# A change to a kernel

A Trainium2 kernel in Tile for eight cores. Each change is traced through the code before it is run; then its result is given, and at the end why.

## The inputs

From the reference program:

~~~python
D_MODEL = 1024
BATCH = 1
SEQ = 1024
DEPTH = 1
CHUNK = 64
LEFT_CHUNKS = 8
BAND = LEFT_CHUNKS + 1
N_MEM = 256
D_MIX = D_MODEL
ATT_HEADS = 8
ATT_HEAD_DIM = 64
D_ATT = ATT_HEADS * ATT_HEAD_DIM
CONV_GROUPS = 8
CONV_GROUP_DIM = 64
D_CONV = CONV_GROUPS * CONV_GROUP_DIM
CONV_W = 3
MAX_REL = 256
N_REL = 2 * MAX_REL + 1
D_IN_PROJ = 3 * D_ATT + 3 * D_CONV
X_HEADS = 4
X_HEAD_DIM = 128
D_X = X_HEADS * X_HEAD_DIM
N_EXPERTS = 32
TOP_K = 4
D_FF = D_MODEL
SWIGLU_LIMIT = 7.0
SWIGLU_ALPHA = 1.702
EXPERT_BLOCK = 128
EPS = 1e-6
NEG_INF = -1e30
kernel_name = "hybrid_chunk_attn_shortconv_memxattn_moe"
_drawn_inputs = setup_float32
def setup_float32(seed: int = 0) -> dict:
    key = jax.random.key(0)
    ks = jax.random.split(key, 26)
    f32 = jnp.float32
    def nrm(k, shape, scale):
        return jax.random.normal(k, shape, f32) * scale
    def gain(k, shape):
        return 1.0 + 0.1 * jax.random.normal(k, shape, f32)
    L = DEPTH
    return {
        "x": nrm(ks[0], (BATCH, SEQ, D_MODEL), 1.0),
        "mem": nrm(ks[1], (BATCH, N_MEM, D_MODEL), 1.0),
        "norm_mix_g": gain(ks[2], (L, D_MODEL)),
        "w_in": nrm(ks[3], (L, D_MODEL, D_IN_PROJ), D_MODEL ** -0.5),
        "q_norm_g": gain(ks[4], (L, ATT_HEAD_DIM)),
        "k_norm_g": gain(ks[5], (L, ATT_HEAD_DIM)),
        "rel_bias": nrm(ks[6], (L, ATT_HEADS, N_REL), 0.5),
        "conv_w": nrm(ks[7], (L, CONV_W, D_CONV), 0.5),
        "out_norm_a_g": gain(ks[8], (L, D_ATT)),
        "out_norm_b_g": gain(ks[9], (L, D_CONV)),
        "w_out": nrm(ks[10], (L, D_MIX, D_MODEL), D_MIX ** -0.5),
        "norm_xattn_g": gain(ks[11], (L, D_MODEL)),
        "norm_mem_g": gain(ks[12], (L, D_MODEL)),
        "w_xq": nrm(ks[13], (L, D_MODEL, D_X), D_MODEL ** -0.5),
        "w_xkv": nrm(ks[14], (L, D_MODEL, 2 * D_X), D_MODEL ** -0.5),
        "xq_norm_g": gain(ks[15], (L, X_HEAD_DIM)),
        "xk_norm_g": gain(ks[16], (L, X_HEAD_DIM)),
        "w_xo": nrm(ks[17], (L, D_X, D_MODEL), D_X ** -0.5),
        "norm_ffn_g": gain(ks[18], (L, D_MODEL)),
        "w_router": nrm(ks[19], (L, D_MODEL, N_EXPERTS), D_MODEL ** -0.5),
        "b_router": nrm(ks[20], (L, N_EXPERTS), 0.01),
        "w_gate_up": nrm(ks[21], (L, N_EXPERTS, D_MODEL, 2 * D_FF), D_MODEL ** -0.5),
        "b_gate_up": nrm(ks[22], (L, N_EXPERTS, 2 * D_FF), 0.02),
        "w_down": nrm(ks[23], (L, N_EXPERTS, D_FF, D_MODEL), D_FF ** -0.5),
        "b_down": nrm(ks[24], (L, N_EXPERTS, D_MODEL), 0.02),
    }
def setup_float32(seed=0):
    import zlib
    import numpy as np
    out = dict(_drawn_inputs(seed))
    spreads = {}
    factors = {'b_gate_up': 6.836, 'b_down': 7.877}
    for name, (base, spread) in spreads.items():
        noise = np.random.default_rng([zlib.crc32(name.encode()), seed]).standard_normal(out[name].shape)
        drawn = base * np.exp(spread * noise) if base else spread * noise
        out[name] = __import__('jax').numpy.asarray(drawn.astype(out[name].dtype))
    for name, factor in factors.items():
        out[name] = (out[name] * factor).astype(out[name].dtype)
    return out
def setup_inputs():
    return {k: jnp.asarray(v).astype(jnp.bfloat16) for k, v in setup_float32(0).items()}
~~~

## The kernel

This version passes the check below. Parts that the changes do not touch are left out, as marked.

~~~python
import concourse.bass as bass
from concourse import mybir
from concourse.libnrt import PhysicalAddress, logical_to_physical_core_id
from concourse.replica_groups import get_dma_mask_from_physical
BF = mybir.dt.bfloat16
F32 = mybir.dt.float32
H = mybir.dt.float16
I32 = mybir.dt.int32
U32 = mybir.dt.uint32
ALL = ("core_a", "core_b", "hbm")
A = mybir.AluOpType
AF = mybir.ActivationFunctionType
AX = mybir.AxisListType
GROUPS = [list(range(8))]
EPS = 1e-6
C = 256
NE = 4
def input_shard_spec():
    return {
        "x": (None, ALL, None),
        "rel_bias": (None, ALL, None),
        "conv_w": (None, None, ALL),
        "w_xkv": (None, None, ALL),
        "w_gate_up": (None, ALL, None, None),
        "b_gate_up": (None, ALL, None),
        "w_down": (None, ALL, None, None),
        "b_down": (None, ALL, None),
    }
def kernel(tc, ins, outs):
    nc = tc.nc
    V, S, PE, G = nc.vector, nc.scalar, nc.tensor, nc.gpsimd
# ... lines 32 to 35 left out
    top = stack.enter_context(tc.sbuf_pool(name="top", bufs=1))
    wpool = stack.enter_context(tc.sbuf_pool(name="wpool", bufs=1))
    dr = stack.enter_context(tc.tile_pool(name="dr", bufs=1, space=bass.MemoryType.DRAM))
    p1 = ExitStack()
    a = p1.enter_context(tc.sbuf_pool(name="a", bufs=1))
    b2 = p1.enter_context(tc.sbuf_pool(name="b2", bufs=2))
    ps = p1.enter_context(tc.psum_pool(name="ps", bufs=2))
    R2 = 10
    S.add_instruction(mybir.InstLoadActFuncSet(act_func_set_id=6, name=nc.get_next_instruction_name(), engine=mybir.EngineType.Activation))
    x_own = a.tile([128, 1024], BF, name="x_own")
    nc.sync.dma_start(out=x_own[:], in_=ins["x"][0])
    pid = nc.sync.partition_id()
    w_in_b = a.tile([128, 8, 384], BF, name="w_in_b", tag="w8")
    wi = ins["w_in"][0]
    for slot, g in enumerate((0, 1, 2, 4, 3, 5)):
        nc.sync.dma_start(out=w_in_b[:, :, slot * 64:(slot + 1) * 64],
                          in_=wi[:, bass.ds(pid * 64 + g * 512, 64)].rearrange("(p k) c -> p k c", p=128))
    gm_b = a.tile([128, 2, 8], BF, name="gm_b")
    for i, nm in enumerate(("norm_mix_g", "norm_mem_g")):
        nc.sync.dma_start(out=gm_b[:, i, :], in_=ins[nm][0].rearrange("(p k) -> p k", p=128))
    ones_f = top.tile([128, 128], F32, name="ones_f")
    V.memset(ones_f[:], 1.0)
    ident = top.tile([128, 128], BF, name="ident")
    ident_h = top.tile([128, 128], H, name="ident_h")
    G.affine_select(out=ident_h[:], in_=ones_f[:], pattern=[[-1, 128]], compare_op=A.is_equal, fill=0.0, base=0, channel_multiplier=1)
    G.tensor_copy(ident[:], ident_h[:])
    epst = top.tile([128, 1], F32, name="epst")
    V.memset(epst[:], EPS)
    def rstd(pool, src, scale, name, shape, eps=None, dt=F32, bufs=2):
        t = pool.tile(shape, F32, name=name + "_ln", tag="rs_ln" + str(shape), bufs=1)
        r = pool.tile(shape, dt, name=name + "_rs", tag="rs_rs" + str(shape) + str(dt), bufs=bufs)
        S.activation(t[:], src, AF.Ln, bias=(epst if eps is None else eps)[0:shape[0], :], scale=scale)
        S.activation(r[:], t[:], AF.Exp, scale=-0.5)
        return r
    def transpose_to(dst, src_t, evac, tag="tp"):
        tp = ps.tile([128, 8, 128], H, name="tp", tag="tp")
        for k in range(8):
            PE.transpose(tp[:, k, :], src_t[:, k::8], ident_h[:])
        evac(dst, tp)
    junk = a.tile([128, 1024], H, name="junk")
    hT2 = [a.tile([128, 8, 4, 128], H, name=f"hT{i}", tag=f"hTh{i}") for i in range(2)]
    hTo = b2.tile([128, 8, 128], H, name="hTo", tag="r2", bufs=R2)
    ss = a.tile([128, 2], F32, name="ss")
    S.activation(junk[:, 0:512], x_own[:, 0:512], AF.Square, accum_out=ss[:, 0:1])
    V.scalar_tensor_tensor(junk[:, 512:1024], x_own[:, 512:1024], 1.0, x_own[:, 512:1024], A.mult, A.mult, accum_out=ss[:, 1:2])
    ssum = a.tile([128, 1], F32, name="ssum")
    V.tensor_tensor(ssum[:], ss[:, 0:1], ss[:, 1:2], A.add)
    rx = rstd(b2, ssum[:], 1.0 / 1024, "rx", [128, 1])
    xn = b2.tile([128, 1024], H, name="xn", tag="r2", bufs=R2)
    V.tensor_scalar(xn[:], x_own[:], rx[:], None, A.mult)
    for i in range(2):
        tp = ps.tile([128, 8, 128], H, name="tp", tag="tp")
        for k in range(4):
            PE.transpose(tp[:, k, :], xn[:, 4 * i + k::8], ident_h[:])
        (V.tensor_copy if i == 0 else S.copy)(hTo[:, 4 * i:4 * i + 4, :], tp[:, 0:4, :])
    with tc.collective(replica_groups=GROUPS, shared_outs=[hT2[0][:], hT2[1][:]], sems=2) as cc:
        for i in range(2):
# ... lines 93 to 97 left out
    NOSYNC = mybir.DependencyInfo(mybir.DependencyClass.NoSync, mybir.DependencyReason.SCHED_ONLY)
    def later(i):
        tc.add_manual_dep(i.ins, trig.name, NOSYNC, reason="issue order")
    warm = ps.tile([128, 512], F32, name="warm", tag="mm")
    for _ in range(16):
        PE.matmul(warm[:], lhsT=ident_h[:], rhs=xn[:, 0:512], start=True, stop=True)
    anti = top.tile([128, 128], BF, name="anti")
    G.affine_select(out=anti[:], in_=ones_f[:], pattern=[[1, 128]], compare_op=A.is_equal, fill=0.0, base=-127, channel_multiplier=1)
    ustrict = top.tile([128, 128], BF, name="ustrict")
    G.affine_select(out=ustrict[:], in_=ones_f[:], pattern=[[1, 128]], compare_op=A.is_gt, fill=0.0, base=0, channel_multiplier=-1)
    ones_bf = top.tile([128, 128], BF, name="ones_bf")
    V.memset(ones_bf[:], 1.0)
    ones128 = top.tile([128, 128], BF, name="ones128")
    V.memset(ones128[:], 1.0 / 128)
    blk64 = top.tile([128, 128], BF, name="blk64")
# ... lines 113 to 115 left out
    blk512 = top.tile([128, 128], BF, name="blk512")
# ... lines 117 to 119 left out
    epsy = top.tile([128, 1], F32, name="epsy")
    V.memset(epsy[0:64, :], EPS)
    V.memset(epsy[64:128, :], EPS / 4096)
    iota_c = top.tile([128, C], F32, name="iota_c")
    G.iota(iota_c[:], [[1, C]], base=0, channel_multiplier=0, allow_small_or_imprecise_dtypes=True)
    iota_b = top.tile([128, C], BF, name="iota_b")
    G.tensor_copy(iota_b[:], iota_c[:])
    trash = top.tile([128, 2], F32, name="trash")
    G.iota(trash[:], [[128, 2]], base=1024, channel_multiplier=1, allow_small_or_imprecise_dtypes=True)
    info = top.tile([128, 8, NE, 5], BF, name="info")
    G.iota(info[:, :, :, 0], [[0, 8], [0, NE]], base=0, channel_multiplier=1, allow_small_or_imprecise_dtypes=True)
    G.iota(info[:, :, :, 1], [[128, 8], [0, NE]], base=0, channel_multiplier=0, allow_small_or_imprecise_dtypes=True)
    V.memset(info[:, :, :, 2], 1.0)
    scan01 = top.tile([128, NE, 8], F32, name="scan01")
    V.memset(scan01[:], 1.0)
    V.memset(scan01[:, :, 0:1], 0.0)
    def scale_rows(eng, dst, w, g, n):
        for k in range(n):
            eng.tensor_scalar(dst[:, k, :], w[:, k, :], g[:, k:k + 1], None, A.mult)
    ext = nc.dram_tensor("ext_bias", [768], BF)
    nc.sync.dma_start(out=ext[:][0:384].rearrange("(o n) -> o n", o=1), in_=ins["rel_bias"][0][:, 129:513])
    with nc.allow_non_contiguous_dma(reason="tiny"):
        nc.sync.dma_start(out=ext[:][384:768].rearrange("(o n u) -> o n u", o=1, u=1), in_=bass.AP(ins["rel_bias"], 512, [[1, 1], [0, 384], [1, 1]]))
    ms_t = []
    for i in range(2):
        t = b2.tile([128, 1024], BF, name=f"mem{i}", tag="r2", bufs=R2)
        later(G.memset(t[0:1, 0:1], 0.0))
        nc.sync.dma_start(out=t[:], in_=mem[i * 128:(i + 1) * 128, :])
        ms_t.append(t)
    w_xkv_b = b2.tile([128, 8, 128], BF, name="w_xkv_b", tag="r2", bufs=R2)
    later(G.memset(w_xkv_b[0:1, 0, 0:1], 0.0))
    nc.sync.dma_start(out=w_xkv_b[:], in_=ins["w_xkv"][0].rearrange("(p k) c -> p k c", p=128))
    par_b = a.tile([128, 24], BF, name="par_b")
    later(G.memset(par_b[:], 0.0))
    with nc.allow_non_contiguous_dma(reason="tiny"):
        nc.sync.dma_start(out=par_b[0:64, 16:17], in_=ins["q_norm_g"][0].rearrange("(p o) -> p o", o=1))
        nc.sync.dma_start(out=par_b[64:128, 16:17], in_=ins["k_norm_g"][0].rearrange("(p o) -> p o", o=1))
        nc.sync.dma_start(out=par_b[64:128, 19:22], in_=ins["conv_w"][0].rearrange("w c -> c w"))
        nc.sync.dma_start(out=par_b[:, 17:18], in_=ins["xq_norm_g"][0].rearrange("(p o) -> p o", o=1))
        nc.sync.dma_start(out=par_b[:, 18:19], in_=ins["xk_norm_g"][0].rearrange("(p o) -> p o", o=1))
        nc.sync.dma_start(out=par_b[0:64, 8:16], in_=ins["out_norm_a_g"][0].rearrange("(r p) -> p r", p=64))
        nc.sync.dma_start(out=par_b[64:128, 8:16], in_=ins["out_norm_b_g"][0].rearrange("(r p) -> p r", p=64))
    bias = a.tile([128, 5, 128], BF, name="bias")
    later(G.memset(bias[0:1, :, 0:1], 0.0))
    for j in range(5):
        nc.sync.dma_start(out=bias[:, j, :], in_=bass.AP(ext, 512 - 128 * j, [[1, 128], [1, 128]]))
    par = a.tile([128, 24], F32, name="par")
    g_x, g_o, gqk, gxf, cw = par[:, 0:8], par[:, 8:16], par[:, 16:17], par[:, 17:19], par[:, 19:22]
    bguf = top.tile([128, NE, 16], F32, name="bguf")
    def after(dst, src):
        G.tensor_copy(dst, src)
    w_xq_b = a.tile([128, 8, 512], BF, name="w_xq_b", tag="w8")
    wo = ins["w_out"][0].rearrange("(h r p) n -> h p r n", h=2, p=64)
    w_xo = a.tile([128, 4, 1024], BF, name="w_xo", tag="w8b")
    x3 = top.tile([128, 1024], F32, name="x3")
    h3 = top.tile([128, 1024], H, name="h3")
    bdn = top.tile([128, NE, 8], BF, name="bdn")
    NQ = 4
    CW = 1024 // NQ
    zbufs = [dr.tile([1280, CW], BF, name=f"zbuf{i}") for i in range(NQ)]
    hbuf = dr.tile([1024, 1024], H, name="hbuf")
    zero = a.tile([128, 512], BF, name="zero")
    later(G.memset(zero[:], 0.0))
    wgu_t, wdn_t = [None] * NE, [None] * NE
    def after_act(dst, src):
        S.copy(dst, src)
    def load_gu(e, pool, tag, gate=None, after=after, dyn=None, n=8):
        wg = wgu_t[e] if n < 0 else pool.tile([128, 8, 2048], BF, name=f"wgu{e}", tag=tag)
        ks = range(n) if n > 0 else range(8 + n, 8)
        if gate is not None:
            for k in ks:
                after(wg[0:1, k, 0:1], gate)
        if dyn is None:
            src = ins["w_gate_up"][0, e].rearrange("(p k) n -> p k n", p=128)
        else:
            src = ins["w_gate_up"][0, bass.ds(dyn, 1)].rearrange("o (p k) n -> p (o k) n", p=128)
        for k in ks:
            nc.sync.dma_start(out=wg[:, k, :], in_=src[:, k, :])
        wgu_t[e] = wg
        return wg
    def load_dn(e, pool, tag, gate=None, after=after, dyn=None, n=4):
        wd = wdn_t[e] if n < 0 else pool.tile([128, 8, 1024], BF, name=f"wdn{e}", tag=tag)
        ks = range(0, 2 * n, 2) if n > 0 else range(8 + 2 * n, 8, 2)
        if gate is not None:
            for k in ks:
                after(wd[0:1, k, 0:1], gate)
        if dyn is None:
            src = ins["w_down"][0, e].rearrange("(p k) n -> p k n", p=128)
        else:
            src = ins["w_down"][0, bass.ds(dyn, 1)].rearrange("o (p k) n -> p (o k) n", p=128)
        for k in ks:
            nc.sync.dma_start(out=wd[:, k:k + 2, :], in_=src[:, k:k + 2, :])
        wdn_t[e] = wd
        return wd
    gz = a.tile([128, 1], F32, name="gz")
    V.tensor_scalar(gz[:], hTo[:, 7, 0:1], 0.0, None, A.mult)
    gm = a.tile([128, 2, 8], F32, name="gm")
    V.tensor_scalar(gm[:].rearrange("p i k -> p (i k)"), gm_b[:].rearrange("p i k -> p (i k)"), gz[:], None, A.add)
    g_mix, g_mem = gm[:, 0, :], gm[:, 1, :]
    w_in = a.tile([128, 8, 384], H, name="w_in", tag="w6")
    w_xkv = a.tile([128, 8, 128], H, name="w_xkv")
    scale_rows(V, w_in, w_in_b, g_mix, 8)
    mss = a.tile([128, 2], F32, name="mss")
    later(G.memset(bguf[0:1, 0, 0:1], 0.0))
    later(G.memset(w_xq_b[0:1, 0, 0:1], 0.0))
    later(G.memset(w_xo[0:1, 0, 0:1], 0.0))
    nc.sync.dma_start(out=w_xq_b[:], in_=ins["w_xq"][0].rearrange("(p k) c -> p k c", p=128))
    nc.sync.dma_start(out=w_xo[:], in_=ins["w_xo"][0].rearrange("(h p) n -> p h n", p=128))
    g_ffn = a.tile([128, 1024], BF, name="g_ffn")
    later(G.memset(g_ffn[0:1, 0:1], 0.0))
    g_xb = a.tile([128, 1024], BF, name="g_xb")
    later(G.memset(g_xb[0:1, 0:1], 0.0))
    nc.sync.dma_start(out=g_xb[:], in_=bass.AP(ins["norm_xattn_g"], 0, [[0, 128], [1, 1024]]))
    nc.sync.dma_start(out=g_ffn[:], in_=bass.AP(ins["norm_ffn_g"], 0, [[0, 128], [1, 1024]]))
    w_r = a.tile([128, 8, 32], BF, name="w_r")
    later(G.memset(w_r[0:1, 0, 0:1], 0.0))
    nc.sync.dma_start(out=w_r[:], in_=ins["w_router"][0].rearrange("(p k) c -> p k c", p=128))
    b_r = a.tile([128, 32], BF, name="b_r")
    later(G.memset(b_r[0:1, 0:1], 0.0))
    nc.sync.dma_start(out=b_r[:], in_=bass.AP(ins["b_router"], 0, [[0, 128], [1, 32]]))
    G.dma_start(out=bguf[:], in_=ins["b_gate_up"][0].rearrange("e (p c) -> p e c", p=128))
    gk = a.tile([128, 1], F32, name="gk")
    V.tensor_scalar(gk[:], hT2[1][:, 0, 0, 0:1], 0.0, None, A.mult)
    V.tensor_scalar(par[:], par_b[:], gk[:], None, A.add)
    qn = b2.tile([128, 1024], H, name="qn", tag="r2", bufs=R2)
    kn = b2.tile([128, 1024], H, name="kn", tag="r2", bufs=R2)
    vcg = b2.tile([128, 1024], H, name="vcg", tag="r2", bufs=R2)
    bgs = b2.tile([128, 1024], H, name="bgs", tag="r2", bufs=R2)
    u = a.tile([128, 1026], H, name="u")
    cdiag = a.tile([128, 3, 128], H, name="cdiag")
    vtok = b2.tile([128, 8, 128], H, name="vtok", tag="r2", bufs=R2)
    yT = a.tile([128, 1024], H, name="yT")
    AB = [ps.tile([128, 2, 512], F32, name="AB", tag="big") for _ in range(2)]
    Cc = [ps.tile([128, 512], F32, name="Cc", tag="mm") for _ in range(2)]
    def proj(kh, hf, ms=(0, 1, 2)):
        for m in ms:
            dst = {0: AB[hf][:, 0, :], 1: AB[hf][:, 1, :], 2: Cc[hf][:]}[m]
            for k in range(4):
                PE.matmul(dst, lhsT=w_in[:, 4 * kh + k, m * 128:(m + 1) * 128], rhs=hT2[kh][:, 4 * hf:4 * hf + 4, k, :], start=kh == 0 and k == 0, stop=kh == 1 and k == 3, skip_group_check=True)
    HF = [slice(hf * 512, hf * 512 + 512) for hf in range(2)]
    hi = slice(64, 128)
    msqs, rs, hms, sps, pts, pTs, yps = {}, {}, [], {}, {}, {}, {}
    def square(hf):
        sq = b2.tile([128, 512], BF, name="sq", tag="sq")
        S.activation(sq[:], AB[hf][:, 0, :], AF.Square)
        msqs[hf] = sq
    def meansq(hf):
        msq = ps.tile([128, 512], F32, name="msq", tag="tp")
        PE.matmul(msq[:], lhsT=blk64[:], rhs=msqs[hf][:], start=True, stop=True)
        rs[hf] = rstd(b2, msq[:], 1.0, "rqk", [128, 512], bufs=1)
    def evac_b(hf):
        S.copy(bgs[hi, HF[hf]], Cc[hf][0:64, :])
    def evac_v(hf):
        V.tensor_copy(vcg[:, HF[hf]], AB[hf][:, 1, :])
    def evac_u(hf):
        V.scalar_tensor_tensor(u[hi, 2 + hf * 512:514 + hf * 512], Cc[hf][hi, :], 1.0 / 64, vcg[hi, HF[hf]], A.mult, A.mult)
    def evac_qk(hf):
        V.scalar_tensor_tensor(qn[0:64, HF[hf]], AB[hf][0:64, 0, :], gqk[0:64, :], rs[hf][0:64, :], A.mult, A.mult)
        V.scalar_tensor_tensor(kn[0:64, HF[hf]], AB[hf][hi, 0, :], gqk[hi, :], rs[hf][hi, :], A.mult, A.mult)
    def vtr(hf):
        tp = ps.tile([128, 8, 128], H, name="tpv", tag="tp")
        for i in range(4):
            tb = 4 * hf + i
            PE.transpose(tp[:, i, :], vcg[:, tb * 128:(tb + 1) * 128], ident_h[:])
        V.tensor_copy(vtok[:, 4 * hf:4 * hf + 4, 0:64], tp[:, 0:4, 0:64])
    def mem_sq(i):
        S.activation(junk[:], ms_t[i][:], AF.Square, bias=gz[:], accum_out=mss[:, i:i + 1])
    def mem_norm():
        mrs = rstd(b2, mss[:], 1.0 / 1024, "rm", [128, 2])
        for i in range(2):
            hm = b2.tile([128, 1024], H, name="hm", tag="r2", bufs=R2)
            V.tensor_scalar(hm[:], ms_t[i][:], mrs[:, i:i + 1], None, A.mult)
            hms.append(hm)
    def nkj(b):
        nk = min(b, 4) + 1
        return nk, 5 - nk
    def scores(b):
        nk, j0 = nkj(b)
        if b == 1:
            sp = (sps["t"], 512)
        else:
            t = ps.tile([128, 1024], F32, name="sp", tag="big")
            sps["t"] = t
            sp = (t, 0)
        t, o = sp
        sps[b] = sp
        q_b = qn[:, b * 128:(b + 1) * 128]
        at = lambda j, n=1: t[:, o + (j - j0) * 128:o + (j - j0 + n) * 128]
        for j in range(j0, 5):
            first = (j - j0) % 4 == 0
            PE.matmul(at(j), lhsT=bias[:, j, :], rhs=anti[:], start=first, stop=False, skip_group_check=True)
        kb = (b - nk + 1) * 128
        n1 = min(nk, 4)
        PE.matmul(at(j0, n1), lhsT=q_b, rhs=kn[:, kb:kb + n1 * 128], start=False, stop=True, skip_group_check=True)
        if nk == 5:
            PE.matmul(at(4), lhsT=q_b, rhs=kn[:, b * 128:(b + 1) * 128], start=False, stop=True, skip_group_check=True)
    def soft(b):
        nk, j0 = nkj(b)
        t, o = sps[b]
        src = t[:, o:o + nk * 128]
        negm = b2.tile([128, 1], F32, name="negm", tag="negm", bufs=3)
        V.tensor_reduce(negm[:], src, AX.X, A.max, negate=True)
        pt = b2.tile([128, 640], H, name="pt", tag="pt", bufs=3)
        S.activation(pt[:, 0:nk * 128], src, AF.Exp, bias=negm[:])
        pts[b] = pt
    def ptr(b):
        nk, j0 = nkj(b)
        tp = ps.tile([128, 1024], H, name="tpp", tag="tp")
        for j in range(nk):
            PE.transpose(tp[:, j * 128:(j + 1) * 128], pts[b][:, j * 128:(j + 1) * 128], ident_h[:])
        pT = b2.tile([128, 640], H, name="pT", tag="pT")
        V.tensor_copy(pT[:, 0:nk * 128], tp[:, 0:nk * 128])
        pTs[b] = pT
    def pv(b):
        nk, j0 = nkj(b)
        yp = ps.tile([128, 128], F32, name="yp", tag="mm")
        for j in range(nk):
            PE.matmul(yp[:], lhsT=vtok[:, b - nk + 1 + j, :], rhs=pTs[b][:, j * 128:(j + 1) * 128], start=j == 0, stop=j == nk - 1)
        yps[b] = yp
    def fin_l(b):
        ld = b2.tile([64, 128], F32, name="ld", tag="ld")
        S.activation(ld[:], yps[b][hi, :], AF.Ln)
        S.activation(ld[:], ld[:], AF.Exp, scale=-1.0)
        sps[b] = ld
    def fin(b):
        V.tensor_tensor(yT[0:64, b * 128:(b + 1) * 128], yps[b][0:64, :], sps[b][:], A.mult)
    def conv(hf):
        cvp = ps.tile([128, 512], F32, name="cvp", tag="mm")
        for w in range(3):
            PE.matmul(cvp[:], lhsT=cdiag[:, w, :], rhs=u[:, hf * 512 + w:hf * 512 + w + 512], start=w == 0, stop=w == 2)
        V.tensor_tensor(yT[hi, HF[hf]], cvp[hi, :], bgs[hi, HF[hf]], A.mult)
    hmT = [b2.tile([128, 8, 128], H, name=f"hmT{i}", tag="r2", bufs=R2) for i in range(2)]
    kvm = a.tile([128, 256], H, name="kvm")
    def mem_tr(i):
        transpose_to(hmT[i][:], hms[i], lambda d, t: S.copy(d, t[:]))
    def mem_kv(i):
        kvp = ps.tile([128, 128], F32, name="kvp", tag="mm")
        for k in range(8):
            PE.matmul(kvp[:], lhsT=w_xkv[:, k, :], rhs=hmT[i][:, k, :], start=k == 0, stop=k == 7)
        S.copy(kvm[:, i * 128:(i + 1) * 128], kvp[:])
    att = ExitStack()
    att.enter_context(tc.manual_schedule(engines={PE.engine, V.engine, S.engine}))
    V.tensor_scalar(gqk[0:64, :], gqk[0:64, :], 0.125, None, A.mult)
    V.memset(bias[0:64, 4, 0:64], -1e30)
    V.memset(bias[64:128, 0, 64:128], -1e30)
    V.memset(qn[64:128, :], 0.0)
    V.memset(kn[64:128, :], 0.0)
    V.memset(u[0:64, :], 0.0)
    V.memset(u[64:128, 0:2], 0.0)
    V.memset(vtok[:, :, 64:128], 1.0)
    proj(0, 0)
    proj(1, 0, (0,))
    mem_sq(0)
    square(0)
    proj(1, 0, (1,))
    evac_v(0)
    proj(1, 0, (2,))
    meansq(0)
    evac_b(0)
    evac_u(0)
    evac_qk(0)
    mem_sq(1)
    proj(0, 1)
    vtr(0)
    scores(0)
    scores(1)
    soft(0)
    soft(1)
    proj(1, 1, (0,))
    square(1)
    mem_norm()
    ptr(0)
    proj(1, 1, (1,))
    meansq(1)
    evac_v(1)
    proj(1, 1, (2,))
    evac_b(1)
    evac_qk(1)
    ptr(1)
    pv(0)
    vtr(1)
    scores(2)
    pv(1)
    evac_u(1)
    for w in range(3):
        G.tensor_scalar(cdiag[:, w, :], ident_h[:], cw[:, w:w + 1], None, A.mult)
    G.tensor_tensor(w_xkv[:], w_xkv_b[:], g_mem.unsqueeze(2).to_broadcast([128, 8, 128]), A.mult)
    w_out = []
    for n in range(2):
        t = a.tile([128, 8, 512], BF, name=f"w_out{n}", tag=f"hTh{n}")
        after(t[0:1, 0, 0:1], w_xq_b[0:1, 0, 0:1])
        after(t[64:65, 0, 0:1], w_xq_b[64:65, 0, 0:1])
        for q in range(2):
            nc.sync.dma_start(out=t[64 * q:64 * q + 64, :, :], in_=wo[q][:, :, n * 512:(n + 1) * 512])
        w_out.append(t)
    load_gu(0, wpool, "wguA", w_out[1][0:1, 0, 0:1])
    for b in range(2, 8):
        fin_l(b - 2)
        soft(b)
        if b > 2:
            ptr(b - 1)
        if b < 7:
            scores(b + 1)
        if b > 2:
            pv(b - 1)
        fin(b - 2)
        if b == 2 or b == 3:
            mem_tr(b - 2)
        if b == 3 or b == 4:
            mem_kv(b - 3)
            conv(b - 3)
        if b == 4:
            kva = a.tile([128, 8, 256], H, name="kva")
            with tc.collective(replica_groups=GROUPS, shared_outs=[kva[:]], sems=1) as cc:
                inc = cc.remote_dma_broadcast_einops(kva[:], kvm[:], remote_sem=cc.sems[0], repeat="R p f -> S p R f")
                cc.wait_inc(cc.sems[0], inc, acquire=[kva[:]])
    ptr(7)
    fin_l(6)
    fin(6)
    pv(7)
    fin_l(7)
    fin(7)
    att.close()
    gx = a.tile([128, 1], F32, name="gx")
    V.tensor_scalar(gx[:], gxf[:, 0:1], gxf[:, 1:2], 128.0 ** -0.5, A.mult, A.mult)
    knx = a.tile([128, 4, 256], H, name="knx")
    vx = a.tile([128, 8, 128], H, name="vx")
    def memory_keys():
        ksq = b2.tile([128, 4, 256], BF, name="ksq", tag="r2", bufs=R2)
        S.activation(ksq[:], kva[:, 0:4, :], AF.Square)
        for i in range(2):
            kms = ps.tile([128, 512], F32, name="kms", tag="mm")
            PE.matmul(kms[:], lhsT=ones128[:], rhs=ksq[:, 2 * i:2 * i + 2, :], start=True, stop=True)
            r = rstd(b2, kms[:], 1.0, "rk", [128, 512], bufs=1)
            V.tensor_tensor(knx[:, 2 * i:2 * i + 2, :].rearrange("p h m -> p (h m)"), kva[:, 2 * i:2 * i + 2, :].rearrange("p h m -> p (h m)"), r[:], A.mult)
        tp = ps.tile([128, 8, 128], H, name="tpx", tag="tp")
        for hh in range(4):
            for i in range(2):
                PE.transpose(tp[:, hh * 2 + i, :], kva[:, 4 + hh, i * 128:(i + 1) * 128], ident_h[:])
        V.tensor_copy(vx[:], tp[:])
        return ksq[:, 2:4, :]
    Y = a.tile([128, 8, 128], H, name="Y")
# ... lines 462 to 464 left out
    warm = ps.tile([128, 2, 512], F32, name="warm2", tag="big")
    def keep_warm(rhs, n):
        for _ in range(n):
            PE.matmul(warm[:, 0, :], lhsT=(ident if rhs.dtype == BF else ident_h)[:], rhs=rhs, start=True, stop=True)
    keep_warm(memory_keys(), 9)
    ysq = b2.tile([128, 8, 128], BF, name="ysq", tag="r2", bufs=R2)
    V.tensor_tensor(ysq[:, 0:4, :], Y[:, 0:4, :], Y[:, 0:4, :], A.mult)
    S.activation(ysq[:, 4:8, :], Y[:, 4:8, :], AF.Square)
    gateY = Y[0:1, 0, 0:1]
    load_gu(1, wpool, "wguB", gateY)
    load_dn(0, wpool, "wdnA", gateY)
    G.tensor_scalar(zero[0:1, 0:1], gateY, 0.0, None, A.mult)
    after(bdn[0:1, 0, 0:1], gateY)
    with nc.allow_non_contiguous_dma(reason="tiny"):
        nc.sync.dma_start(out=bdn[:], in_=ins["b_down"][0].rearrange("e (m p) -> p e m", p=128))
    for i in range(NQ):
        nc.sync.dma_start(out=zbufs[i][:].rearrange("(k p) n -> p k n", p=128), in_=zero[:, 0:CW].unsqueeze(1).to_broadcast([128, 10, CW]))
    yms = ps.tile([128, 128], F32, name="yms", tag="mm")
    for rr in range(8):
        PE.matmul(yms[:], lhsT=blk512[:], rhs=ysq[:, rr, :], start=rr == 0, stop=rr == 7)
    ry = rstd(b2, yms[:], 1.0, "ry", [128, 128], epsy, dt=F32)
    Yn = b2.tile([128, 8, 128], H, name="Yn", tag="r2", bufs=R2)
    mix = ps.tile([128, 2, 512], F32, name="mix", tag="big")
    for rr in range(8):
        V.scalar_tensor_tensor(Yn[:, rr, :], Y[:, rr, :], g_o[:, rr:rr + 1], ry[:], A.mult, A.mult)
    for n in range(2):
        PE.matmul(mix[:, n, :], lhsT=ident[:], rhs=x_own[:, n * 512:(n + 1) * 512], start=True, stop=False)
        for rr in range(8):
            PE.matmul(mix[:, n, :], lhsT=Yn[:, rr, :], rhs=w_out[n][:, rr, :], start=False, stop=rr == 7)
    keep_warm(Yn[:, 4:8, :], 12)
    x2 = b2.tile([128, 1024], F32, name="x2", tag="r4", bufs=1)
    xg32 = b2.tile([128, 1024], F32, name="xg32", tag="xg32", bufs=1)
    def norm_rows(res, nm, gain, dst, copy):
        s1 = b2.tile([128, 2], F32, name=nm + "s2", tag="nrs2")
        for n in range(2):
            h = slice(n * 512, (n + 1) * 512)
            S.activation(junk[:, h], res[:, n, :], AF.Square, accum_out=s1[:, n:n + 1])
            V.tensor_tensor(xg32[:, h], res[:, n, :], gain[:, h], A.mult)
        st = b2.tile([128, 1], F32, name=nm + "s", tag="nrs")
        V.tensor_scalar(st[:], s1[:, 0:1], 1.0 / 1024, EPS, A.mult, A.add)
        r = rstd(b2, s1[:, 1:2], 1.0 / 1024, nm, [128, 1], st)
        V.tensor_scalar(dst[:, 0:512], xg32[:, 0:512], r[:], None, A.mult)
        S.activation(dst[:, 512:1024], xg32[:, 512:1024], AF.Copy, scale=r[:])
        V.tensor_copy(copy[:].rearrange("p (n d) -> p n d", n=2), res[:])
    h2 = b2.tile([128, 1024], H, name="h2", tag="r2", bufs=R2)
    norm_rows(mix, "r2", g_xb, h2, x2)
    h2T = b2.tile([128, 8, 128], H, name="h2T", tag="r2", bufs=R2)
    def split_copy(d, t):
        V.tensor_copy(d[:, 0:4, :], t[:, 0:4, :])
        S.copy(d[:, 4:8, :], t[:, 4:8, :])
    transpose_to(h2T, h2, split_copy)
    xqp = ps.tile([128, 512], F32, name="xqp", tag="mm")
# ... lines 517 to 519 left out
    x2p = a.tile([128, 2, 1024], BF, name="x2p", tag="w6")
    G.tensor_copy(x2p[:, 0, :], x2[:])
    G.tensor_tensor(x2p[:, 1, :], x2[:], x2p[:, 0, :], A.subtract)
    qsq = a.tile([128, 4], F32, name="qsq")
    qx = a.tile([128, 4, 128], H, name="qx")
# ... lines 525 to 530 left out
    tp = ps.tile([128, 8, 128], H, name="tpq", tag="tp")
    for hh in range(4):
        PE.transpose(tp[:, hh, :], qx[:, hh, :], ident_h[:])
    qxT = a.tile([128, 4, 128], H, name="qxT")
    V.tensor_scalar(qxT[:], tp[:, 0:4, :], gx[:], None, A.mult)
    sx = ps.tile([128, 4, 256], F32, name="sx", tag="big")
    px = b2.tile([128, 4, 256], H, name="px", tag="r2", bufs=R2)
    mx = a.tile([128, 4], F32, name="mx")
    dx = a.tile([128, 4], F32, name="dx")
    rdx = a.tile([128, 4], F32, name="rdx")
    tp = ps.tile([128, 8, 128], H, name="tpm", tag="tp")
    pxT = b2.tile([128, 8, 128], H, name="pxT", tag="r2", bufs=R2)
    ox = ps.tile([128, 4, 128], F32, name="ox", tag="mm")
    oxT = a.tile([128, 4, 128], H, name="oxT")
    for hh in range(4):
        PE.matmul(sx[:, hh, :], lhsT=qxT[:, hh, :], rhs=knx[:, hh, :], start=True, stop=True)
    keep_warm(qxT[:], 7)
    for hh in range(4):
        V.tensor_reduce(mx[:, hh:hh + 1], sx[:, hh, :], AX.X, A.max, negate=True)
        V.tensor_tensor(mx[:, hh:hh + 1], mx[:, hh:hh + 1], rq[:, hh:hh + 1], A.mult)
        S.activation(px[:, hh, :], sx[:, hh, :], AF.Exp, bias=mx[:, hh:hh + 1], scale=rq[:, hh:hh + 1], accum_out=dx[:, hh:hh + 1])
    for hh in range(4):
        V.reciprocal(rdx[:, hh:hh + 1], dx[:, hh:hh + 1])
        V.tensor_scalar(px[:, hh, :], px[:, hh, :], rdx[:, hh:hh + 1], None, A.mult)
        for i in range(2):
            PE.transpose(tp[:, hh * 2 + i, :], px[:, hh, i * 128:(i + 1) * 128], ident_h[:])
        (V.tensor_copy if hh % 2 == 0 else S.copy)(pxT[:, 2 * hh:2 * hh + 2, :], tp[:, 2 * hh:2 * hh + 2, :])
    for hh in range(4):
        for i in range(2):
            PE.matmul(ox[:, hh, :], lhsT=vx[:, hh * 2 + i, :], rhs=pxT[:, hh * 2 + i, :], start=i == 0, stop=i == 1)
        (V.tensor_copy if hh % 2 == 1 else S.copy)(oxT[:, hh, :], ox[:, hh, :])
    xo = ps.tile([128, 2, 512], F32, name="xo", tag="big")
    for n in range(2):
        for i in range(2):
            PE.matmul(xo[:, n, :], lhsT=ident[:], rhs=x2p[:, i, n * 512:(n + 1) * 512], start=i == 0, stop=False)
        for hh in range(4):
            PE.matmul(xo[:, n, :], lhsT=oxT[:, hh, :], rhs=w_xo[:, hh, n * 512:(n + 1) * 512], start=False, stop=hh == 3)
    norm_rows(xo, "r3", g_ffn, h3, x3)
    gates = top.tile([128, 8, NE], F32, name="gates")
    gall = top.tile([128, 8, NE], F32, name="gall")
    with tc.collective(replica_groups=GROUPS, shared_outs=[hbuf[:], gall[:]], sems=2) as cc:
        inc = cc.remote_dma_broadcast_einops(hbuf[:], h3[:], remote_sem=cc.sems[0], repeat="R p f -> S (R p) f")
        cc.wait_inc(cc.sems[0], inc, acquire=[hbuf[:]])
        h3T = b2.tile([128, 8, 128], H, name="h3T", tag="r2", bufs=R2)
        transpose_to(h3T, h3, split_copy)
        lgp = ps.tile([128, 32], F32, name="lgp", tag="mm")
        for k in range(8):
            PE.matmul(lgp[:], lhsT=h3T[:, k, :], rhs=w_r[:, k, :], start=k == 0, stop=k == 7)
        lg = a.tile([128, 32], F32, name="lg")
        V.tensor_tensor(lg[:], lgp[:], b_r[:], A.add)
        t8 = a.tile([128, 8], F32, name="t8")
        V.max(t8[:], lg[:])
        nm8 = a.tile([128, 1], F32, name="nm8")
        V.tensor_scalar(nm8[:], t8[:, 0:1], -1.0, None, A.mult)
        ex = a.tile([128, 32], F32, name="ex")
        S.activation(ex[:], lg[:], AF.Exp, bias=nm8[:])
        gmr = a.tile([128, 32], F32, name="gmr")
        gs = a.tile([128, 1], F32, name="gs")
# ... lines 589 to 593 left out
    gsent = top.tile([128, 1], F32, name="gsent")
# ... lines 595 to 601 left out
    for i in range(2):
        for lst, nm in ((gT, "gt"), (sT, "st"), (lT, "lt")):
            t = m1.tile([128, C], BF, name=f"{nm}{i}")
            G.memset(t[:], 0.0)
            lst.append(t)
        t = m1.tile([128, 8, C], BF, name=f"yTe{i}")
# ... lines 608 to 610 left out
    NB = C // 128
# ... lines 612 to 614 left out
    bdnf = m1.tile([128, NE, 8], F32, name="bdnf")
    V.tensor_copy(bdnf[:], bdn[:])
    V.tensor_scalar(bguf[:, :, 1::2], bguf[:, :, 1::2], 1.0, None, A.add)
    msk = m1.tile([128, 8, NE], BF, name="msk")
    V.tensor_scalar(msk[:], gall[:], 0.0, None, A.is_gt)
    mflat = msk[:].rearrange("p r e -> p (r e)")
    rt = psr.tile([128, 512], F32, name="rt")
    totp = rt[:, 0:32].rearrange("p (r e) -> p r e", r=8)
    PE.matmul(totp.rearrange("p r e -> p (r e)"), lhsT=ones_bf[:], rhs=mflat, start=True, stop=True)
    intra = rt[:, 32:64].rearrange("p (r e) -> p r e", r=8)
    PE.matmul(intra.rearrange("p r e -> p (r e)"), lhsT=ustrict[:], rhs=mflat, start=True, stop=True)
    tot = m1.tile([128, NE, 8], F32, name="tot")
    V.tensor_copy(tot[:], totp.rearrange("p r e -> p e r"))
    incl = m1.tile([128, NE, 8], F32, name="incl")
    V.tensor_tensor_scan(incl[:].rearrange("p e r -> p (e r)"), scan01[:].rearrange("p e r -> p (e r)"), tot[:].rearrange("p e r -> p (e r)"), 0.0, A.mult, A.add)
    pcnt = m1.tile([1, 1], I32, name="pcnt")
    pmax = m1.tile([1, 1], F32, name="pmax")
    V.tensor_reduce(pmax[:], incl[0:1, :, 7], AX.X, A.max)
    V.tensor_scalar(pcnt[:], pmax[:], float(C - 1), None, A.add)
    V.tensor_scalar(pcnt[:], pcnt[:], C.bit_length() - 1, None, A.arith_shift_right)
    V.tensor_scalar(pcnt[:], pcnt[:], -1, 0, A.add, A.max)
    npass = nc.values_load(pcnt[0:1, 0:1], min_val=0, max_val=1024 // C - 1)
    base = m1.tile([128, NE, 8], F32, name="base")
    V.tensor_tensor(base[:], incl[:], tot[:], A.subtract)
    pos = base
    V.scalar_tensor_tensor(pos[:], intra.rearrange("p r e -> p e r"), 1.0, base[:], A.add, A.add)
    V.tensor_tensor(pos[:], pos[:], msk[:].rearrange("p r e -> p e r"), A.mult)
    V.tensor_scalar(pos[:], pos[:], -1.0, None, A.add)
    V.tensor_copy(info[:, :, :, 3], gall[:])
    ghi = m1.tile([128, 8, NE], F32, name="ghi")
    V.tensor_copy(ghi[:], info[:, :, :, 3])
    V.tensor_tensor(info[:, :, :, 4], gall[:], ghi[:], A.subtract)
    def slot_tables(e, pool, idp, sfx="", pos=pos):
        oh = ohp.tile([128, 8, C], BF, name="oh", tag="oh")
# ... lines 649 to 653 left out
        idf5 = pool.tile([128, NB, 5], F32, name="idf5", tag="idf5")
        V.tensor_copy(idf5[:].rearrange("p b c -> p (b c)"), idp)
        tok = pool.tile([128, NB], F32, name="tok", tag="tok")
        V.tensor_tensor(tok[:], idf5[:, :, 0], idf5[:, :, 1], A.add)
        idg = pool.tile([128, NB], U32, name="idg", tag=f"idg{e}{sfx}")
        V.tensor_copy(idg[:], tok[:])
        inv = pool.tile([128, NB], F32, name="inv", tag="inv")
        V.tensor_scalar(inv[:], idf5[:, :, 2], -1.0, -1.0, A.mult, A.subtract)
        V.tensor_tensor(inv[:], inv[:], trash[:, 0:NB], A.mult)
        V.tensor_tensor(inv[:], inv[:], tok[:], A.add)
        ids = pool.tile([128, NB], U32, name="ids", tag=f"ids{e}{sfx}")
        V.tensor_copy(ids[:], inv[:])
        gsl = pool.tile([128, NB], F32, name="gsl", tag=f"gsl{e}{sfx}")
# ... lines 667 to 669 left out
    def gather(idg, bk, pool, bufs=4, tag="xg"):
        xg = pool.tile([128, 1024], H, name="xg", tag=tag, bufs=bufs)
        gathered.append(G.indirect_dma_start(out=xg[:], out_offset=None, in_=hbuf[:], in_offset=bass.IndirectOffsetOnAxis(ap=idg[:, bk:bk + 1], axis=0)))
        return xg
    def behind_gather(dst, src):
        cp = G.tensor_copy(dst, src)
        tc.add_manual_dep(cp.ins, gathered[-1].ins.name, NOSYNC, reason="issue order")
    def load_x(xg_l, psm, behind=None):
        xgT = m2.tile([128, 8, C], BF, name="xgT", tag="xgT")
        for bk in range(NB):
            xg = xg_l[bk]
            tp = psm.tile([128, 8, 128], H, name="tpe", tag="tp")
            for k in range(8):
                t = PE.transpose(tp[:, k, :], xg[:, k::8], ident_h[:])
                if behind is not None and k == 0:
                    tc.add_manual_dep(t.ins, behind[0].ins.name, NOSYNC, reason="issue order")
            (V.tensor_copy if bk % 2 == 1 and behind is None else S.copy)(xgT[:, :, bk * 128:(bk + 1) * 128], tp[:])
        return xgT
    def gate_up(e, j, wg, xgT, actT, psm, dyn=True):
        gl = psm.tile([128, 2, C], F32, name="gl", tag="gl", bufs=3)
# ... lines 690 to 704 left out
    def down(e, m, wd, actT, yt, psm, dyn=True):
        yp = psm.tile([128, C], F32, name="ype", tag="ype")
        p = (lambda ap: ap.shape_from_register(rP[e])) if dyn else (lambda ap: ap)
        v = (lambda ap: ap.shape_from_register(rV[e])) if dyn else (lambda ap: ap)
        for j in range(8):
            lhsT = wd[:, j, m * 128:(m + 1) * 128] if dyn else wd[:, j, bass.ds(m * 128, 128)]
            PE.matmul(p(yp[:]), lhsT=lhsT, rhs=p(actT[:, j, :]), start=j == 0, stop=j == 7)
        y, bd = (yt[:, m, :], bdnf[:, e, m:m + 1]) if dyn else (yt[:, bass.ds(m, 1), :].rearrange("p m c -> p (m c)"), bdnf[:, e, bass.ds(m, 1)])
        V.tensor_scalar(v(y), v(yp[:]), 1.0 / 1.702, bd, A.mult, A.add)
    NM = 8 // NQ
    SYNC = mybir.DependencyInfo(mybir.DependencyClass.Sync, mybir.DependencyReason.DATA)
    writes = [[] for _ in range(NQ)]
    def rows():
        return m2.tile([128, 1024], BF, name="yr", tag="yr", bufs=3)
    def put(tab, yt, qs, psm, free=True, yrs=None):
        idg, ids, gsl = tab
        new = {q: [] for q in qs}
        for bk in range(NB):
            tp = psm.tile([128, 8, 128], BF, name="tpy", tag="tp")
# ... lines 724 to 728 left out
            for q in qs:
# ... lines 730 to 732 left out
                for p_ in writes[q]:
                    tc.add_manual_dep(w.ins, p_.name, SYNC, reason="adds of an earlier expert to these rows")
# ... lines 735 to 744 left out
    def load_regs(e, engs, src=None):
        cn = cnt[0:1, e:e + 1]
        if src is not None:
            cnl = m1.tile([1, 1], I32, name="cnl")
# ... lines 749 to 761 left out
    if True:
        if True:
# ... lines 764 to 766 left out
            with none.Else():
                posx = m1.tile([128, NE, 8], F32, name="posx")
                V.tensor_copy(posx[:], pos[:])
                rot = m1.tile([128, 16], F32, name="rot")
                def rotate(parts):
                    n = parts[0].shape[1:]
                    tv = rot[:, 0:n[0]]
                    V.tensor_copy(tv, parts[0])
                    for i in range(NE - 1):
                        V.tensor_copy(parts[i], parts[i + 1])
                    V.tensor_copy(parts[NE - 1], tv)
                with tc.For_i(0, npass):
                    V.tensor_scalar(posx[:], posx[:], float(-C), None, A.add)
                    with tc.For_i(0, NE) as ex_i:
# ... lines 781 to 784 left out
                        actT = m2.tile([128, 8, C], BF, name="actT", tag="actT")
# ... lines 786 to 800 left out
    wm = psm.tile([128, 512], F32, name="wm", tag="ype")
    def keep_busy(n, cols):
        for _ in range(n):
            PE.matmul(wm[:, 0:cols], lhsT=ident_h[:], rhs=h3[:, 0:cols], start=True, stop=True)
    c3 = m1.tile([1, 2], F32, name="c3")
    V.tensor_scalar(c3[:, 0:1], tabs[0][2][0:1, 0:1], 0.0, 3.0, A.mult, A.add)
    cnt = m1.tile([1, NE], I32, name="cnt")
# ... lines 808 to 820 left out
    for e in range(NE):
        actT = m2.tile([128, 8, C], BF, name="actT", tag="actT")
# ... lines 823 to 845 left out
    zr = wpool.tile([128, 2, NQ, 8, CW], BF, name="zr", tag="wguB")
    zin, rall = [zr[:, 0, q] for q in range(NQ)], [zr[:, 1, q] for q in range(NQ)]
    e = NE - 1
    res = m1.tile([128, 1024], BF, name="res")
    yrs = [rows() for _ in range(NB)]
    with tc.collective(replica_groups=GROUPS, shared_outs=[*zin, *rall], sems=2 * NQ + 2) as cc:
        for q in range(NQ):
# ... lines 853 to 858 left out
            for trig in list(nc.cur_bb.bb.instructions)[n0:]:
                for p_ in writes[q]:
                    tc.add_manual_dep(trig, p_.name, SYNC, reason="every block of the last expert")
            cc.wait_inc(cc.sems[q], inc, acquire=[zin[q]])
        for q in range(NQ):
            cols = slice(q * CW, (q + 1) * CW)
            fp = psm.tile([128, CW], F32, name="fp", tag="ype")
# ... lines 866 to 868 left out
        for arm in tc.SwitchCoreId([mybir.EngineType.Pool, mybir.EngineType.SP], n=128):
# ... lines 870 to 881 left out
            if rank != 0:
                cc.wait_inc(cc.sems[2 * NQ], NQ * masks[rank].bit_count(), acquire_for_writing=[res[:]], block_collective=True)
        cc.wait_inc(cc.sems[2 * NQ + 1], NQ * nc.gpsimd.remote_dma_broadcast_local_sem_inc, acquire_for_writing=[z_[:] for z_ in zbufs], block_collective=True)
    stack.close()
~~~

## The check

Each version is built for the chip and then run in the instruction-level simulator with its race detector on. The run must end, and the outputs must be finite and agree with the reference within bounds. A version can fail by a data race, a semaphore race, a deadlock, NaN or inf, wrong values, a read of memory that it has not written, or a refusal by the build. The simulator fills memory that was never written with NaN and refuses most reads of bytes that still belong to an earlier tile. Tile gives a tile its slot at its first write; tiles of one tag take their slots in the order in which the code first writes them, while other ready work may be reordered; a deadlock over slots is found when the kernel is built. The race detector takes semaphore waits and drains, with what follows from them, as order. Queue order serves between TensorE's matmuls and transposes, except in the row-tile case below; on another engine it does not order a compute instruction's write after an earlier compute instruction's read, whatever the distance. It also counts as data races, when nothing orders them, two engines on one PSUM bank and 32-partition quadrant, reads included; two matmuls from different row tiles of one tiling mode into one bank and quadrant; and two Pool instructions in which different Q7 cores both read or both write the same 16 partitions, the cores being counted from each operand's start partition. A wait on an engine's compute instruction covers its earlier compute instructions. Most reads of SBUF or PSUM bytes last written under another tensor's name are refused, padding included.

## Change 1, to the kernel above

~~~diff
--- before.py
+++ after.py
@@ -161,8 +161,7 @@
         nc.sync.dma_start(out=par_b[64:128, 8:16], in_=ins["out_norm_b_g"][0].rearrange("(r p) -> p r", p=64))
     bias = a.tile([128, 5, 128], BF, name="bias")
     later(G.memset(bias[0:1, :, 0:1], 0.0))
-    for j in range(5):
-        nc.sync.dma_start(out=bias[:, j, :], in_=bass.AP(ext, 512 - 128 * j, [[1, 128], [1, 128]]))
+    nc.sync.dma_start(out=bias[:], in_=bass.AP(ext, 0, [[1, 128], [128, 5], [1, 128]]))
     par = a.tile([128, 24], F32, name="par")
     g_x, g_o, gqk, gxf, cw = par[:, 0:8], par[:, 8:16], par[:, 16:17], par[:, 17:19], par[:, 19:22]
     bguf = top.tile([128, NE, 16], F32, name="bguf")
@@ -240,7 +239,6 @@
     G.dma_start(out=bguf[:], in_=ins["b_gate_up"][0].rearrange("e (p c) -> p e c", p=128))
     gk = a.tile([128, 1], F32, name="gk")
     V.tensor_scalar(gk[:], hT2[1][:, 0, 0, 0:1], 0.0, None, A.mult)
-    V.tensor_scalar(par[:], par_b[:], gk[:], None, A.add)
     qn = b2.tile([128, 1024], H, name="qn", tag="r2", bufs=R2)
     kn = b2.tile([128, 1024], H, name="kn", tag="r2", bufs=R2)
     vcg = b2.tile([128, 1024], H, name="vcg", tag="r2", bufs=R2)
@@ -251,7 +249,7 @@
     yT = a.tile([128, 1024], H, name="yT")
     AB = [ps.tile([128, 2, 512], F32, name="AB", tag="big") for _ in range(2)]
     Cc = [ps.tile([128, 512], F32, name="Cc", tag="mm") for _ in range(2)]
-    def proj(kh, hf, ms=(0, 1, 2)):
+    def proj(kh, hf, ms=(2, 0, 1)):
         for m in ms:
             dst = {0: AB[hf][:, 0, :], 1: AB[hf][:, 1, :], 2: Cc[hf][:]}[m]
             for k in range(4):
@@ -298,7 +296,7 @@
         if b == 1:
             sp = (sps["t"], 512)
         else:
-            t = ps.tile([128, 1024], F32, name="sp", tag="big")
+            t = ps.tile([128, 512], F32, name="sp2", tag="tp") if b == 2 else ps.tile([128, 1024], F32, name="sp", tag="big")
             sps["t"] = t
             sp = (t, 0)
         t, o = sp
@@ -307,7 +305,7 @@
         at = lambda j, n=1: t[:, o + (j - j0) * 128:o + (j - j0 + n) * 128]
         for j in range(j0, 5):
             first = (j - j0) % 4 == 0
-            PE.matmul(at(j), lhsT=bias[:, j, :], rhs=anti[:], start=first, stop=False, skip_group_check=True)
+            PE.matmul(at(j), lhsT=bias[:, 4 - j, :], rhs=anti[:], start=first, stop=False, skip_group_check=True)
         kb = (b - nk + 1) * 128
         n1 = min(nk, 4)
         PE.matmul(at(j0, n1), lhsT=q_b, rhs=kn[:, kb:kb + n1 * 128], start=False, stop=True, skip_group_check=True)
@@ -344,7 +342,7 @@
     def fin(b):
         V.tensor_tensor(yT[0:64, b * 128:(b + 1) * 128], yps[b][0:64, :], sps[b][:], A.mult)
     def conv(hf):
-        cvp = ps.tile([128, 512], F32, name="cvp", tag="mm")
+        cvp = ps.tile([128, 512], F32, name="cvp", tag="tp")
         for w in range(3):
             PE.matmul(cvp[:], lhsT=cdiag[:, w, :], rhs=u[:, hf * 512 + w:hf * 512 + w + 512], start=w == 0, stop=w == 2)
         V.tensor_tensor(yT[hi, HF[hf]], cvp[hi, :], bgs[hi, HF[hf]], A.mult)
@@ -359,47 +357,46 @@
         S.copy(kvm[:, i * 128:(i + 1) * 128], kvp[:])
     att = ExitStack()
     att.enter_context(tc.manual_schedule(engines={PE.engine, V.engine, S.engine}))
-    V.tensor_scalar(gqk[0:64, :], gqk[0:64, :], 0.125, None, A.mult)
-    V.memset(bias[0:64, 4, 0:64], -1e30)
-    V.memset(bias[64:128, 0, 64:128], -1e30)
     V.memset(qn[64:128, :], 0.0)
     V.memset(kn[64:128, :], 0.0)
     V.memset(u[0:64, :], 0.0)
     V.memset(u[64:128, 0:2], 0.0)
     V.memset(vtok[:, :, 64:128], 1.0)
     proj(0, 0)
-    proj(1, 0, (0,))
+    proj(1, 0)
     mem_sq(0)
+    evac_b(0)
     square(0)
-    proj(1, 0, (1,))
+    proj(0, 1, (2,))
+    meansq(0)
     evac_v(0)
-    proj(1, 0, (2,))
-    meansq(0)
-    evac_b(0)
+    V.tensor_scalar(par[:], par_b[:], gk[:], None, A.add)
+    V.tensor_scalar(gqk[0:64, :], gqk[0:64, :], 0.125, None, A.mult)
     evac_u(0)
+    mem_sq(1)
+    proj(0, 1, (0, 1))
     evac_qk(0)
-    mem_sq(1)
-    proj(0, 1)
+    V.memset(bias[0:64, 0, 0:64], -1e30)
+    V.memset(bias[64:128, 4, 64:128], -1e30)
     vtr(0)
     scores(0)
     scores(1)
     soft(0)
     soft(1)
-    proj(1, 1, (0,))
+    mem_norm()
+    proj(1, 1)
+    evac_b(1)
     square(1)
-    mem_norm()
     ptr(0)
-    proj(1, 1, (1,))
+    ptr(1)
     meansq(1)
+    pv(0)
+    scores(2)
     evac_v(1)
-    proj(1, 1, (2,))
-    evac_b(1)
+    soft(2)
+    pv(1)
+    vtr(1)
     evac_qk(1)
-    ptr(1)
-    pv(0)
-    vtr(1)
-    scores(2)
-    pv(1)
     evac_u(1)
     for w in range(3):
         G.tensor_scalar(cdiag[:, w, :], ident_h[:], cw[:, w:w + 1], None, A.mult)
@@ -412,28 +409,29 @@
         for q in range(2):
             nc.sync.dma_start(out=t[64 * q:64 * q + 64, :, :], in_=wo[q][:, :, n * 512:(n + 1) * 512])
         w_out.append(t)
-    load_gu(0, wpool, "wguA", w_out[1][0:1, 0, 0:1])
-    for b in range(2, 8):
-        fin_l(b - 2)
+    scores(3)
+    for b in range(3, 8):
+        fin_l(b - 3)
         soft(b)
-        if b > 2:
-            ptr(b - 1)
+        ptr(b - 1)
         if b < 7:
             scores(b + 1)
-        if b > 2:
-            pv(b - 1)
-        fin(b - 2)
-        if b == 2 or b == 3:
-            mem_tr(b - 2)
+        pv(b - 1)
+        fin(b - 3)
         if b == 3 or b == 4:
-            mem_kv(b - 3)
             conv(b - 3)
-        if b == 4:
+            mem_tr(b - 3)
+        if b == 4 or b == 5:
+            mem_kv(b - 4)
+        if b == 5:
             kva = a.tile([128, 8, 256], H, name="kva")
             with tc.collective(replica_groups=GROUPS, shared_outs=[kva[:]], sems=1) as cc:
                 inc = cc.remote_dma_broadcast_einops(kva[:], kvm[:], remote_sem=cc.sems[0], repeat="R p f -> S p R f")
                 cc.wait_inc(cc.sems[0], inc, acquire=[kva[:]])
+            load_gu(0, wpool, "wguA", w_out[1][0:1, 0, 0:1])
+    fin_l(5)
     ptr(7)
+    fin(5)
     fin_l(6)
     fin(6)
     pv(7)
~~~

### Trace

1. The diff, hunk by hunk.
 - (a) The five loads of `bias` become one DMA, with block order reversed.
 - (b) The write of `par` leaves the set-up code.
 - (c) `proj` takes default order (2, 0, 1), touching `Cc` (tag `mm`) and `AB` (tag `big`).
 - (d) For b == 2 the score tile is `sp2`, [128, 512] F32, tag `tp`.
 - (e) `scores` reads `bias[:, 4 - j, :]`.
 - (f) `cvp` moves from tag `mm` to `tp`.
 - (g) The manually scheduled sequence is reordered. `par`, `gqk` and the bias memsets move in, `vtr(1)` goes after `pv(1)`, and `soft(2)` moves forward.
 - (h) The loop starts at b = 3, with `fin(b - 3)` in place of `fin(b - 2)`. `mem_kv` moves to b = 4 and 5, and `load_gu(0)` to b = 5.

2. Bias indices. The old block j held ext[512 - 128j + p + f]; the new block j holds ext[128j + p + f]. So new block 4 - j equals old block j, which is what `lhsT=bias[:, 4 - j, :]` reads. The largest index is 127 + 512 + 127 = 766, inside 768. The masks move from block 4 to 0 and from 0 to 4, consistently. The memsets precede `scores(0)` in the text and write bytes that PE then reads, so Tile makes a dependency. The values agree.

3. Is `par` read before its new write? `gqk` is scaled right after it. `evac_qk(0)`, `cdiag` through `cw`, and `gx` all come later in the text. `evac_u(0)` and `evac_v(0)` read no part of `par`. This is closed by `V.tensor_scalar(par[:], par_b[:], gk[:], None, A.add)` standing before `evac_qk(0)`.

4. PSUM space. `tp` has 2 slots of one bank, since [128, 8, 128] H is 2048 bytes. `mm` has 2 slots of one bank, and `big` has 2 slots of two banks. That makes 2 + 2 + 4 = 8 banks, and the Trainium skill's PSUM page gives 8 per partition. `sp2` is 2048 bytes and so is `cvp`, so both fit a `tp` slot. For b = 2, nk = 3 uses columns 0 to 383, inside `sp2`. No space fault, and `mm` has exactly two slots.

5. `proj` order. Each of the three destinations still has its start at kh == 0, k == 0 and its stop at kh == 1, k == 3, and each lies in its own bank. `proj(0, 1, (2,))` followed by `proj(0, 1, (0, 1))` covers all three once. Accumulation is intact.

6. `big` slots. `AB[0]` and `AB[1]` take both. `scores(0)` needs one back, and `AB[0]` has its last reader in `evac_qk(0)`, which precedes it on V. `scores(3)` follows `soft(1)`, the last reader of the first `sp`. Nothing blocks there.

7. `tp` slots early on: msq0, tpv0, tpp0, tpp1, msq1, sp2, tpv1. msq1 needs tpp0 free, through the copy in `ptr(0)`. sp2 needs tpp1 free, through the copy in `ptr(1)`. tpv1 needs msq1 free, through the Ln on S. Each releasing instruction sits earlier in its engine's sequence, so this tag moves on.

8. `mm` slots early on: warm, Cc0, Cc1, yp0, yp1. Cc0 takes the second slot, and Cc1 the one that `warm` leaves. Cc0 is read by `evac_b(0)` and `evac_u(0)`, both early, so yp0 in `pv(0)` takes its slot. Then yp1 in `pv(1)` needs a slot. yp0 is held until `fin_l(0)` and `fin(0)`, which come only at b = 3. The other slot holds Cc1, whose readers are `evac_b(1)` on S and `evac_u(1)` on V. Can `evac_u(1)` run before `pv(1)`?

9. `att.enter_context(tc.manual_schedule(engines={PE.engine, V.engine, S.engine}))` covers this region, so PE, V and S are taken in written order.
 - The new PE order is `pv(0)`, `scores(2)`, `pv(1)`, `vtr(1)`.
 - The new V order is `evac_v(1)`, the reduce of `soft(2)`, the copy of `vtr(1)`, `evac_qk(1)`, `evac_u(1)`.
 - `V.tensor_copy(vtok[:, 4 * hf:4 * hf + 4, 0:64], tp[:, 0:4, 0:64])` reads the four transposes that PE writes in `vtr(1)`, and these stand behind `pv(1)`.

 So `pv(1)` waits for Cc1's slot, hence for `evac_u(1)`. That stands behind the copy of `vtr(1)` on V, which waits for PE transposes behind `pv(1)`. The cycle is closed. Before the change `vtr(1)` came ahead of `pv(1)`, so V could reach `evac_u(1)`.

10. The same tag at b = 4. `pv(2)` at b = 3 takes yp0's slot after `fin(0)`, and `pv(3)` at b = 4 takes yp1's after `fin(1)`. Now yp2 and yp3 hold both slots, and `mem_kv(0)` asks for `kvp`, tag `mm`. The first release is yp2's, through `fin_l(2)` and `fin(2)` at b = 5. On V, `fin(2)` stands behind the copy of `ptr(4)`, whose PE transposes stand behind `mem_kv(0)`. On S, the copy of `kvp` into `kvm` also stands ahead of `fin_l(2)`. This is a second, independent cycle, made by the lag of three in `fin`.

11. Remaining places. `cvp` on `tp` at b = 3 follows tpp2, which V copies earlier, and its own reader on V comes at once. `pt` has three buffers: `soft(3)` reuses pts 0 after `ptr(0)`. `load_gu(0)` at b = 5 still gates on `w_out[1]`, written earlier by name. No other fault appears. The omitted parts (gate_up, load_regs, put, slot_tables) do not bear on this.

12. Weighing. The index, space and definition checks close. Step 9 follows from two `mm` slots and the fixed engine orders, with no timing in it, and step 10 repeats the shape. A deadlock over slots is found when the kernel is built, before values or races can matter. The one reservation is that `manual_schedule` might allow V to bring `evac_u(1)` forward, which its use here speaks against. The forecast is a deadlock, met first at `pv(1)`.

Verdict before the run: it deadlocks (chance of passing: 5 in 100).

### Result

The version deadlocked.

~~~text
concourse.bass_interp.DeadlockException: Deadlock detected!
Tile yp_436 (needed by I-437, InstMatmult from kernel.py::335) is waiting for a slot of tag 'mm' of pool 'ps' (bufs=2); all of that tag's slots are held by Cc_300, yp_424.
Tile wgu3_1829 (needed by I-1830, InstDMACopy from kernel.py::196) is waiting for a slot of tag 'wguA' of pool 'wpool' (bufs=1); all of that tag's slots are held by wgu0_607.
If the tiles on a line above must be live at the same time, raise bufs= for their tag or give some of them another tag.
Core 0, ins I-438, InstMatmult from kernel.py::335 deadlocked waiting for instruction I-437, InstMatmult from kernel.py::335 to start in instruction I-438
Core 0, ins I-440, InstMatmult from kernel.py::281 deadlocked waiting for instruction I-438, InstMatmult from kernel.py::335 to start in instruction I-440
Core 0, ins I-441, InstMatmult from kernel.py::281 deadlocked waiting for instruction I-440, InstMatmult from kernel.py::281 to start in instruction I-441
Core 0, ins I-442, InstMatmult from kernel.py::281 deadlocked waiting for instruction I-441, InstMatmult from kernel.py::281 to start in instruction I-442
Core 0, ins I-444, InstTensorCopy from kernel.py::282 deadlocked waiting for instruction I-440, InstMatmult from kernel.py::281 to complete in instruction I-444
Core 0, ins I-444, InstTensorCopy from kernel.py::282 deadlocked waiting for instruction I-442, InstMatmult from kernels/t
~~~

## Trying a fix

Step 9 found it: yp_436, wanted by I-437 of `pv(1)`, finds `mm` held by Cc_300 (Cc1) and yp_424 (yp0); I-440 and I-444 are `vtr(1)`'s transpose and copy. wgu3_1829 waits downstream. Step 10's cycle needs its own cure: `kvp` off `mm`.

~~~diff
--- before.py
+++ after.py
@@ -352,5 +352,5 @@
         transpose_to(hmT[i][:], hms[i], lambda d, t: S.copy(d, t[:]))
     def mem_kv(i):
-        kvp = ps.tile([128, 128], F32, name="kvp", tag="mm")
+        kvp = ps.tile([128, 128], F32, name="kvp", tag="tp")
         for k in range(8):
             PE.matmul(kvp[:], lhsT=w_xkv[:, k, :], rhs=hmT[i][:, k, :], start=k == 0, stop=k == 7)
@@ -394,9 +394,9 @@
     scores(2)
     evac_v(1)
+    evac_u(1)
     soft(2)
     pv(1)
     vtr(1)
     evac_qk(1)
-    evac_u(1)
     for w in range(3):
         G.tensor_scalar(cdiag[:, w, :], ident_h[:], cw[:, w:w + 1], None, A.mult)
~~~

`evac_u(1)` needs `proj(1, 1)` and `evac_v(1)`, and Cc1's other reader, `evac_b(1)`, which shares the bank, is also written ahead of `pv(1)`, so Cc1 is freed without anything behind `pv(1)`. In `tp`, kvp0 follows `cvp` of `conv(1)`, released on V after `fin(1)`; kvp1 follows kvp0, released on S. Bank totals stay at eight. `mm` then alternates yp tiles, each released by `fin(b - 3)` in time. The remaining risk is a value or race fault that the deadlock hid, perhaps in left-out lines; it seems small. Chance of passing: 86 in 100.

The patched version passed the check.

The run confirms that the order can be built and that values and races pass; the patched version was not run on a chip. The patch cures the fault for the check and keeps the lag of three. It gives up two things: `evac_u(1)` now stands ahead of the reduce of `soft(2)` on V, and `kvp` shares the two `tp` slots with the transposes. No run tested either part alone, so the need for the `kvp` hunk rests on the code.

## Why change 1 failed

The rule is that a tile whose tag has no free slot waits for the last access, read or write, of a tile that holds one, and that under `tc.manual_schedule(engines={PE.engine, V.engine, S.engine})` there must be at least one such holder whose last accesses do not stand, on their own engines, behind work that needs the waiting tile's matmuls or anything PE has behind them. It comes from `bufs=2` of pool `ps` and the fixed engine orders.

Before the change `vtr(1)` came ahead of `pv(1)`, so V could reach `evac_u(1)`. At the loop, `fin(b - 2)` released yp1 at b = 3, ahead of `mem_kv(0)`, and yp2 at b = 4, ahead of `mem_kv(1)`, so `kvp` found its slots in `mm`.

On a chip. The build stops while the instructions are being ordered, so no program exists and nothing reaches a chip.

The trace in hindsight. The forecast was right. Step 9 decided it: PE order, V order and the two `mm` slots give a cycle that the printed waits fit, and step 8 had counted the holders. Step 1(g) is loose: only the write of `par` moves into the manually scheduled sequence, while the scaling of `gqk` and the bias memsets already stood at its head and move down it.

Step 12's doubt, that `manual_schedule` might bring `evac_u(1)` forward, is settled: the copy of `vtr(1)` is reported as stuck, with `Cc[1]` still held.

Step 10's second cycle, `mem_kv(0)` asking for a slot while yp2 and yp3 are held, follows from the code but was not run separately. The patched version does not have it, since `kvp` no longer asks `mm` for a slot.

To carry over. When a manually scheduled sequence is reordered, list for each tag the last access, read or write, on every engine to each tile that holds a slot, and check that for at least one holder neither such an access nor anything ahead of it on its own engine waits, directly or through another engine, for the new tile's first write or for work that stands behind that write.
